# Two-layer attention trunk: MLA layer, MoBA layer, gates and layer norms

A Trainium2 kernel in Tile, and a series of changes to it. Each change is traced through the code, then its result is given.

The Python code first traces every DMA, matmul and elementwise step as an `Op` in a `Schedule`, with `preds` taken from the keyed reads and writes of each `Val`. `order` then simulates the five queues `pe`, `act`, `dve`, `pool` and `sp`, picks one eligible operation at a time, and `emit` calls the closures in that sequence under `tc.manual_schedule()`. An operation is eligible when its predecessors are out, each unborn tile it touches is next in its tag, and every user of the tile `bufs` earlier is out. Weights arrive through `raw` tiles and are split into high and low float32r tiles `wh` and `wl`, and each weight product is three matmul passes into PSUM banks tagged `s`, `pt`, `pv` and `proj`. Two attention layers with gates, output products and layer norms follow one another and write `out`.

## The inputs

The reference program's inputs, by name, type and shape:

~~~text
x: float32 [1, 256, 1024]
mla_w_in: float32 [1, 1024, 2080]
mla_q_norm: float32 [1, 768]
mla_kv_norm: float32 [1, 256]
mla_w_uq: float32 [1, 768, 1536]
mla_w_ukv: float32 [1, 256, 2048]
mla_w_o: float32 [1, 1024, 1024]
moba_w_kv: float32 [1024, 2048]
moba_w_in: float32 [1, 1024, 2048]
moba_w_o: float32 [1, 1024, 1024]
ln_g: float32 [2, 1024]
ln_b: float32 [2, 1024]
~~~

## The kernel

This version passes the check below.

~~~python
import random
import numpy as np
import concourse.bass as bass
import concourse.tile as tile
from concourse import mybir
from concourse._compat import with_exitstack
F32 = mybir.dt.float32
F32R = mybir.dt.float32r
AF = mybir.ActivationFunctionType
ALU = mybir.AluOpType
P = 128
D = 1024
S = 256
H = 16
THETA = 10000.0
LN_EPS = 1e-5
RMS_EPS = 1e-6
ALPHA = (2 * 2) ** 0.25
SCALE_A = 96.0 ** -0.5
SCALE_B = 64.0 ** -0.5
NEG = -1.0e30
GATES_FIRST = 2
RAW_BUFS = 4
HL_BUFS = 7
G_BUFS = 5
LAG = 7
PSUM_BUFS = {"s": 2, "pt": 2, "pv": 1, "proj": 3}
POOL_L = {(n, k) for n in ("vb", "kq", "ga") for k in (1, 3, 5, 7)}
OG_POOL = False
W_B = 1.0
W_I = 0.0
WINDOW = 0.0
HOLD = 0.0
NOISE = 0.0
SEED = 0
class Val:
    def __init__(self, pool, shape, dtype, tag, bufs):
        self.pool, self.shape, self.dtype, self.tag, self.bufs = pool, shape, dtype, tag, bufs
        self.t = None
        self.log = []
        self.ops = []
    def tile(self):
        if self.t is None:
            self.t = self.pool.tile(self.shape, self.dtype, tag=self.tag, name=self.tag, bufs=self.bufs)
        return self.t
    def at(self, key):
        return View(self, key, ())
    def __getitem__(self, i):
        return View(self, None, (lambda a: a[i],))
    def rearrange(self, *a, **k):
        return View(self, None, ()).rearrange(*a, **k)
    def bc(self, shape):
        return View(self, None, ()).bc(shape)
class View:
    def __init__(self, val, key, steps):
        self.val, self.key, self.steps = val, key, steps
    def _add(self, fn):
        return View(self.val, self.key, self.steps + (fn,))
    def at(self, key):
        return View(self.val, key, self.steps)
    def __getitem__(self, i):
        return self._add(lambda a: a[i])
    def rearrange(self, *x, **k):
        return self._add(lambda a: a.rearrange(*x, **k))
    def bc(self, shape):
        return self._add(lambda a: a.to_broadcast(shape))
    def f32(self):
        return self._add(lambda a: a.bitcast(F32))
    def ap(self):
        a = self.val.tile()
        for s in self.steps:
            a = s(a)
        return a
def A(x):
    if isinstance(x, View):
        return x.ap()
    return x.tile() if isinstance(x, Val) else x
class Op:
    __slots__ = ("eng", "dur", "fn", "preds", "succs", "n", "prio", "left", "ready", "end", "size")
LAT = {"pe": 200, "act": 130, "dve": 130, "pool": 130, "sp": 0}
class Schedule:
    def __init__(self):
        self.ops = []
        self.tags = {}
    def val(self, pool, shape, dtype, tag, bufs=1):
        v = Val(pool, shape, dtype, tag, bufs)
        self.tags.setdefault((id(pool), tag), []).append(v)
        return v
    def op(self, eng, dur, fn, r, w, size=0):
        o = Op()
        o.eng, o.dur, o.fn, o.n, o.size = eng, dur, fn, len(self.ops), size
        o.preds, o.succs = {}, []
        for lst, wr in ((r, False), (w, True)):
            for x in lst:
                if isinstance(x, Val):
                    x = View(x, None, ())
                if not isinstance(x, View):
                    continue
                v, k = x.val, x.key
                keep = []
                for e in v.log:
                    hit = e[0] is None or k is None or e[0] == k
                    if hit and (wr or e[2]) and e[1] is not o:
                        o.preds[e[1].n] = True
                        if wr and (k is None or e[0] == k):
                            continue
                    keep.append(e)
                keep.append((k, o, wr))
                v.log = keep
                if not v.ops or v.ops[-1] is not o:
                    v.ops.append(o)
        self.ops.append(o)
        return o
    def lat(self, a, b):
        if a.eng == b.eng:
            return 0 if a.eng in ("pe", "sp") else 60
        return LAT[a.eng]
    def order(self):
        ops = self.ops
        for o in ops:
            for p in o.preds:
                ops[p].succs.append(o)
        extra = {}
        for vals in self.tags.values():
            b = vals[0].bufs
            for i in range(len(vals) - b):
                if vals[i].ops and vals[i + b].ops:
                    for a in vals[i].ops[-2:]:
                        if a.n < vals[i + b].ops[0].n:
                            extra.setdefault(a.n, []).append(vals[i + b].ops[0])
        rnd = random.Random(SEED)
        total = len(ops)
        bl = [0.0] * total
        for o in reversed(ops):
            m = 0.0
            for s in o.succs:
                m = max(m, bl[s.n] + self.lat(o, s))
            for s in extra.get(o.n, ()):
                m = max(m, bl[s.n])
            bl[o.n] = m + o.dur + (2000 + o.size / 360 if o.eng == "sp" else 0)
            o.prio = W_B * bl[o.n] - W_I * o.n + NOISE * rnd.random()
        for o in ops:
            o.left, o.ready = len(o.preds), 0.0
        free = {e: 0.0 for e in ("pe", "act", "dve", "pool", "sp")}
        avail = {e: [] for e in free}
        done, born = {}, set()
        nexts = {k: 0 for k in self.tags}
        users = {}
        for vals in self.tags.values():
            for v in vals:
                users[id(v)] = len(v.ops)
        vend = {}
        for o in ops:
            if o.left == 0:
                avail[o.eng].append(o)
        dma = 0.0
        out = []
        while len(out) < total:
            best = None
            for e, lst in avail.items():
                fe = free[e]
                c, t0 = [], None
                for o in lst:
                    t, ok = max(fe, o.ready), True
                    for v in self.touch[o.n]:
                        if id(v) in born:
                            continue
                        k = (id(v.pool), v.tag)
                        if self.tags[k][nexts[k]] is not v:
                            ok = False
                            break
                        i = nexts[k] - v.bufs
                        if i >= 0:
                            z = done.get(id(self.tags[k][i]))
                            if z is None:
                                ok = False
                                break
                            t = max(t, z)
                    if ok:
                        c.append((t, o))
                        if t0 is None or t < t0:
                            t0 = t
                if not c:
                    continue
                pick = None
                for t, o in c:
                    if t <= t0 + WINDOW and (pick is None or (o.prio, -o.n) > (pick[1].prio, -pick[1].n)):
                        pick = (t, o)
                if HOLD:
                    end = pick[0] + pick[1].dur
                    for t, o in c:
                        if t < end and o.prio > pick[1].prio + HOLD and (t - pick[0]) < 0.5 * pick[1].dur:
                            pick = (t, o)
                if best is None or pick[0] < best[0]:
                    best = pick
            t, o = best
            e = o.eng
            avail[e].remove(o)
            for v in self.touch[o.n]:
                if id(v) not in born:
                    born.add(id(v))
                    nexts[id(v.pool), v.tag] += 1
            free[e] = t + o.dur
            o.end = t + o.dur
            if e == "sp":
                x = max(t + 1100, dma)
                dma = x + o.size / 359.0
                o.end = dma + 900
            for s in o.succs:
                s.left -= 1
                s.ready = max(s.ready, o.end + self.lat(o, s))
                if s.left == 0:
                    avail[s.eng].append(s)
            for v in self.touch[o.n]:
                users[id(v)] -= 1
                vend[id(v)] = max(vend.get(id(v), 0.0), o.end)
                if users[id(v)] == 0:
                    done[id(v)] = vend[id(v)] + 100
            out.append(o)
        self.makespan = max(o.end for o in out)
        return out
    def emit(self):
        self.touch = [[] for _ in self.ops]
        for vals in self.tags.values():
            for v in vals:
                for o in v.ops:
                    self.touch[o.n].append(v)
        for o in self.order():
            o.fn()
def _order():
    o = [("g1", k) for k in range(8)] + [("kr", 0)]
    o += [("ga", c) for c in range(GATES_FIRST)]
    o += [("qr", c) for c in range(4)] + [("kq", 0), ("kq", 1), ("uv", 0), ("uv", 1)]
    g = GATES_FIRST
    for i in range(8):
        if i + 2 < 8:
            o.append(("kq", i + 2))
        if g < 8:
            o.append(("ga", g))
            g += 1
    o += [("oa", k) for k in range(8)] + [("vb", k) for k in range(8)]
    o += [("kb", 0), ("qb", 0), ("kb", 1), ("qb", 1)]
    for i in range(8):
        if i + 2 < 8:
            o += [("kb", i + 2), ("qb", i + 2)]
        o.append(("gb", i))
    o += [("ob", k) for k in range(8)]
    return o
ORDER = _order()
@with_exitstack
def trunk(ctx, tc, xT, xtok, W, gq, gkv, lng, lnb, cosa, sina, coska, sinka, cosb, sinb, maskd, identd, out):
    nc = tc.nc
    PS = bass.MemoryType.PSUM
    cp = ctx.enter_context(tc.tile_pool(name="cp", bufs=1))
    wp = ctx.enter_context(tc.tile_pool(name="wp", bufs=1))
    tp = ctx.enter_context(tc.tile_pool(name="tp", bufs=2))
    pp = ctx.enter_context(tc.tile_pool(name="pp", bufs=2, space=PS))
    ctx.enter_context(tc.manual_schedule())
    sc = Schedule()
    def C(shape, tag, dtype=F32):
        return sc.val(cp, shape, dtype, tag)
    def T(shape, tag, bufs=2, dtype=F32):
        return sc.val(tp, shape, dtype, tag, bufs)
    def bank(tag):
        return sc.val(pp, [P, 512], F32, tag, PSUM_BUFS[tag])
    def is_ps(x):
        return isinstance(x, (View, Val)) and (x.val if isinstance(x, View) else x).pool is pp
    def dma(o, i, size, r=(), w=()):
        sc.op("sp", 450, lambda: nc.sync.dma_start(A(o), A(i)), [i], [o], size)
    def act(o, i, n, func=AF.Copy, scale=1.0, bias=0.0, accum=None):
        dur = (n + (61 if is_ps(i) else 112)) / 1.2
        dur += 93 * (accum is not None) + 93 * isinstance(scale, (View, Val)) + 93 * isinstance(bias, (View, Val))
        def go():
            if func is AF.Copy:
                nc.scalar.copy(A(o), A(i))
            elif accum is None:
                nc.scalar.activation(A(o), A(i), func, bias=A(bias), scale=A(scale))
            else:
                nc.scalar.activation(A(o), A(i), func, bias=A(bias), scale=A(scale), accum_out=A(accum))
        sc.op("act", dur, go, [i, scale, bias], [o] + ([accum] if accum is not None else []))
    def tt(o, a, b, op, n, eng="dve"):
        dur = (n + 66) / 0.96 if eng == "dve" else 140 + 2.11 * n
        e = nc.vector if eng == "dve" else nc.gpsimd
        sc.op(eng, dur, lambda: e.tensor_tensor(A(o), A(a), A(b), op=op), [a, b], [o])
    def stt(o, a, s, b, op0, op1, n):
        dur = (n + 66) / 0.96 + 60 * isinstance(s, (View, Val))
        sc.op("dve", dur, lambda: nc.vector.scalar_tensor_tensor(A(o), A(a), A(s), A(b), op0=op0, op1=op1), [a, s, b], [o])
    def ts(o, a, s1, s2, op0, op1, n, eng):
        e = nc.vector if eng == "dve" else nc.gpsimd
        dur = (n + 66) / 0.96 if eng == "dve" else 240 + 0.87 * n
        if s2 is None:
            fn = lambda: e.tensor_scalar(A(o), A(a), A(s1), None, op0=op0)
        else:
            fn = lambda: e.tensor_scalar(A(o), A(a), A(s1), s2, op0=op0, op1=op1)
        sc.op(eng, dur, fn, [a, s1], [o])
    def mms(calls, o, r, dur):
        def go():
            for (out_, lt, rh, st, sp_) in calls:
                nc.tensor.matmul(A(out_), A(lt), A(rh), start=st, stop=sp_, skip_group_check=True)
        sc.op("pe", dur, go, r, [o])
    def mm_cost(n):
        return 109 if n <= 256 else 216
    def passes(o, ah, al, bh, bl, start, stop, n, r=None):
        mms([(o, ah, bh, start, False), (o, ah, bl, False, False), (o, al, bh, False, stop)],
            o, [ah, al, bh, bl], 3 * mm_cost(n))
    def transposes(o, pairs, r):
        def go():
            for (x, y) in pairs:
                nc.tensor.transpose(A(x), A(y), A(ident))
        sc.op("pe", 108 * len(pairs), go, r + [ident], [o])
    def split(h, l, src, n, scale=None, eng="dve"):
        if scale is None:
            act(h, src, n)
            tt(l, src, h.f32(), ALU.subtract, n, eng)
        else:
            act(h, src, n, AF.Identity, scale=scale)
            stt(l, src, scale, h.f32(), ALU.mult, ALU.subtract, n)
    U = {name: u for u, name in enumerate(ORDER)}
    hls = {}
    extra = {}
    state = {"raw": 0, "hl": 0}
    raws = {}
    def load_raw():
        u = state["raw"]
        n = 768 if ORDER[u][0] == "qr" else 1024
        r = sc.val(wp, [P, 1024], F32, "raw", RAW_BUFS)
        step = 512 if u == 0 else n
        for c in range(0, n, step):
            cs = slice(c, c + step)
            dma(r[:, cs].at(c), W[u, :, cs], step * 512)
        raws[u] = r
        state["raw"] += 1
    def weights(name, k):
        u = U[name, k]
        while state["hl"] <= u:
            v = state["hl"]
            if v not in raws:
                load_raw()
            nm, kk = ORDER[v]
            n = 768 if nm == "qr" else 1024
            if nm in ("oa", "vb", "ob") and kk >= 6:
                if kk == 6:
                    extra["h"] = C([P, 2, 1024], "x_h", F32R)
                    extra["l"] = C([P, 2, 1024], "x_l", F32R)
                h, l = extra["h"][:, kk - 6].at(kk), extra["l"][:, kk - 6].at(kk)
            else:
                h = sc.val(wp, [P, 1024], F32R, "wh", HL_BUFS)[:, :]
                l = sc.val(wp, [P, 1024], F32R, "wl", HL_BUFS)[:, :]
            r = raws.pop(v)
            step = 512 if v == 0 else n
            for c in range(0, n, step):
                cs = slice(c, c + step)
                key = (kk, c)
                split(h[:, cs].at(key), l[:, cs].at(key), r[:, cs].at(c), step,
                      eng="pool" if (nm, kk) in POOL_L else "dve")
            hls[v] = (h, l, kk, 1024 if step == n else 512)
            state["hl"] += 1
        return hls[u]
    def wsl(w, c0, c1):
        h, l, kk, step = w
        key = (kk, c0 // step * step if step != 1024 else 0)
        return h[:, c0:c1].at(key), l[:, c0:c1].at(key)
    xh, xl = C([P, 8, S], "x_h", F32R), C([P, 8, S], "x_l", F32R)
    xraw = C([P, 8, S], "big_h")
    def load_x(c):
        dma(xraw[:, 2 * c:2 * c + 2, :].at(c), xT[:, 2 * c:2 * c + 2, :], 1024 * 256)
        split(xh[:, 2 * c:2 * c + 2, :].at(c), xl[:, 2 * c:2 * c + 2, :].at(c), xraw[:, 2 * c:2 * c + 2, :].at(c), 512)
    def const(src, shape, name, rows=None):
        t = C(shape, name)
        dma(t if rows is None else t[rows], src, shape[-1] * 4 * shape[0])
        return t
    load_x(0)
    weights("g1", 0)
    ones, eps_r, mhalf = C([P, 1], "ones"), C([P, 1], "eps"), C([P, 1], "mhalf")
    for t, val in ((ones, 1.0), (eps_r, RMS_EPS), (mhalf, -0.5)):
        sc.op("dve", 60, lambda t=t, val=val: nc.vector.memset(A(t), val), [], [t])
    load_x(1)
    weights("g1", 1)
    load_x(2)
    weights("g1", 2)
    load_x(3)
    def xs(k):
        return xh[:, k, :].at(k // 2), xl[:, k, :].at(k // 2)
    def chunk(o, w, c0, rhs, ks):
        for i, k in enumerate(ks):
            ah, al = rhs(k)
            h, l = wsl(w, c0 + i * P, c0 + (i + 1) * P)
            passes(o, h, l, ah, al, i == 0, i == len(ks) - 1, S)
    def token_products(name, nk, lhs, tags, lag, done, split_last=False):
        banks = [None, None]
        n1 = nk * (2 if split_last else 1)
        for i in range(max(nk, n1 + lag)):
            for tok in range(2):
                j = i - lag * tok
                if not 0 <= j < (n1 if tok else nk):
                    continue
                if j == 0:
                    banks[tok] = [bank(t) for t in tags[tok]]
                k = j % nk
                w = weights(name, k)
                halves = (j // nk,) if tok and split_last else (0, 1)
                for hf in halves:
                    h, l = wsl(w, hf * 512, hf * 512 + 512)
                    ah, al = lhs(k, tok)
                    passes(banks[tok][hf][:, :], ah, al, h, l, k == 0, k == nk - 1, 512)
                if j == (n1 if tok else nk) - 1:
                    done(tok, banks[tok])
    g1 = [bank("s"), bank("s"), bank("pt"), bank("pt")]
    ch, cl = C([P, 8, S], "act_h", F32R), C([P, 8, S], "act_l", F32R)
    def ckv(k):
        return ch[:, k, :].at(k), cl[:, k, :].at(k)
    def cq(k):
        return ch[:, 2 + k, :].at(2 + k), cl[:, 2 + k, :].at(2 + k)
    for k in range(8):
        w = weights("g1", k)
        for c in range(8):
            h, l = wsl(w, c * P, (c + 1) * P)
            a, b = xs(k)
            passes(g1[c // 2][:, (c % 2) * S:(c % 2) * S + S], h, l, a, b, k == 0 and c % 2 == 0, k == 7, S)
        if k == 0:
            gqs = const(gq, [P, 6], "gqs")
            gkvs = const(gkv, [P, 2], "gkvs")
            ident = const(identd, [P, P], "ident")
            kas = C([P, 2, S], "lng")
            dma(kas[64:128, 0, :], coska, 64 * 1024)
            dma(kas[64:128, 1, :], sinka, 64 * 1024)
            masks = const(maskd, [P, S], "masks")
            cosas = const(cosa, [P, S], "cosas")
            sinas = const(sina, [P, S], "sinas")
            cosbs = const(cosb, [P, S], "cosbs")
            sinbs = const(sinb, [P, S], "sinbs")
    def square(b):
        sq = T([P, 512], "t512")
        act(sq, g1[b], 512, AF.Square)
        return sq
    def row_power(sq, n, name):
        ss = bank("proj")
        for t in range(2):
            mms([(ss[:, t:t + 1], sq[:, c * S + t * P:c * S + (t + 1) * P], ones, c == 0, c == 1) for c in range(2)],
                ss, [sq, ones], 430)
        r = C([P, 2], name)
        act(r, ss[:, 0:2], 2, AF.Identity, scale=1.0 / n, bias=eps_r)
        tt(r, r, mhalf.bc([P, 2]), ALU.pow, 230, "pool")
        return r
    kvsq = square(0)
    for j in range(6):
        b, c = 1 + j // 2, j % 2
        h, l = cq(j)
        split(h, l, g1[b][:, c * S:(c + 1) * S], S, scale=gqs[:, j:j + 1])
    rk = row_power(kvsq, 256, "rk")
    kr_ps = bank("pv")
    chunk(kr_ps[:, :S], weights("kr", 0), 0, xs, range(8))
    rbp = bank("proj")
    for t in range(2):
        mms([(rbp[:, t * P:(t + 1) * P], rk[:, t:t + 1].bc([P, P]), ident, True, True)], rbp, [rk, ident], 325)
    rb = C([P, S], "lnb")
    act(rb, rbp[:, :S], S)
    for c in range(2):
        t = T([P, S], "t256")
        stt(t, g1[0][:, c * S:(c + 1) * S], gkvs[:, c:c + 1], rb, ALU.mult, ALU.mult, S)
        h, l = ckv(c)
        split(h, l, t, S)
    Gs = {}
    def gate(name, j, rhs):
        ps = bank("proj")
        chunk(ps[:, :S], weights(name, j), 0, rhs, range(8))
        t = T([P, S], "t256")
        act(t, ps[:, :S], S, AF.Tanh, scale=0.5)
        g = T([P, S], "G", G_BUFS)
        stt(g, t, 1.0, ps[:, :S], ALU.add, ALU.mult, S)
        Gs[j] = g
    for j in range(GATES_FIRST):
        gate("ga", j, xs)
    qsq = C([P, 512], "lnb")
    for b in range(1, 4):
        sq = square(b)
        if b == 1:
            first = sq
        else:
            tt(qsq, first if b == 2 else qsq, sq, ALU.add, 512, "pool")
    KQ = [C([P, 2, 2, 2, S], "kq%d" % j, F32R) for j in range(2)]
    t1, t2 = T([P, S], "t256"), T([P, S], "t256")
    tt(t1[64:96, :], kr_ps[64:96, :S], kas[64:96, 0, :], ALU.mult, S)
    tt(t2[64:96, :], kr_ps[96:128, :S], kas[96:128, 1, :], ALU.mult, S)
    tt(t1[64:96, :], t1[64:96, :], t2[64:96, :], ALU.add, S)
    for j in range(2):
        for s in range(2):
            key = ("kr", s)
            split(KQ[j][64:96, 0, s, 0, :].at(key), KQ[j][64:96, 0, s, 1, :].at(key), t1[64:96, :], S)
    QR = []
    for g in range(2):
        ps = bank("proj")
        for ab in range(2):
            chunk(ps[:, ab * S:(ab + 1) * S], weights("qr", 2 * g + ab), 0, cq, range(6))
        p3 = ps.rearrange("p (a b) -> p a b", b=S)
        t1, t2 = T([P, 2, S], "t512"), T([P, 2, S], "t512b")
        tt(t1, p3, cosas[:, None, :].bc([P, 2, S]), ALU.mult, 512)
        tt(t2, p3, sinas[:, None, :].bc([P, 2, S]), ALU.mult, 512)
        qr = C([P, 2, 2, S], "m%d" % g, F32R)
        for ab in range(2):
            tt(t1[:, ab, :].at(ab) if False else t1[:, ab, :], t1[:, ab, :], t2[:, 1 - ab, :], ALU.add if ab else ALU.subtract, S, "pool")
        split(qr[:, :, 0, :].at(0), qr[:, :, 1, :].at(1), t1, 512)
        QR.append(qr)
    def kq_mla(p):
        w = weights("kq", p)
        ps = bank("proj")
        chunk(ps[:, :S], w, 0, ckv, range(2))
        chunk(ps[:, S:], w, 2 * P, cq, range(6))
        kq = KQ[p % 2]
        p3 = ps.rearrange("p (a b) -> p a b", b=S)
        for s in range(2):
            split(kq[0:64, :, s, 0, :].at(("n", s)), kq[0:64, :, s, 1, :].at(("n", s)), p3[64 * s:64 * s + 64], 512)
        g, q4 = p // 4, p % 4
        for s in range(2):
            r0 = 32 * q4 + 16 * s
            for ab in range(2):
                dma(kq[64 + 16 * ab:80 + 16 * ab, 1, s].at(("r", s, ab)).f32(), QR[g][r0:r0 + 16, ab].f32(), 32768)
    def scores(heads, keys, scale):
        es = []
        for (kh, kl, qh, ql), kk in zip(heads, keys):
            ps = bank("s")
            for o0, n, q0 in ((0, S, P), (S, P, 0)):
                o = ps[:, o0:o0 + n]
                a, b, c, d = (x.at(None) for x in (qh[:, q0:q0 + P], ql[:, q0:q0 + P], kh[:, 0:n], kl[:, 0:n]))
                mms([(o, a, c, True, False), (o, a, d, False, False), (o, b, c, False, True)], o, [k for k in kk], 3 * 109)
            e = T([P, 384], "e", 3)
            st = T([P, 6], "st", 4)
            for b, (o0, n) in enumerate(((0, S), (S, P))):
                cs = slice(o0, o0 + n)
                def ttr(e=e, ps=ps, st=st, b=b, cs=cs, n=n):
                    nc.vector.tensor_tensor_reduce(
                        A(e[:, cs]), A(ps[:, cs]), A(masks[:, S - n:]), scale=A(scale[b]), scalar=3.0e38,
                        op0=ALU.add, op1=ALU.min, accum_out=A(st[:, b:b + 1]))
                sc.op("dve", (n + 66) / 0.96 + 70, ttr, [ps, masks, scale[b]], [e.at(b), st.at(b)])
                act(e[:, cs].at(b), e[:, cs].at(b), n, AF.Exp, scale=-1.0, bias=st[:, b:b + 1].at(b), accum=st[:, 2 + b:3 + b].at(b))
            sc.op("dve", 80, lambda st=st: nc.vector.reciprocal(A(st[:, 4:6]), A(st[:, 2:4])), [st], [st.at(2)])
            for b, (o0, n) in enumerate(((0, S), (S, P))):
                cs = slice(o0, o0 + n)
                ts(e[:, cs].at(b), e[:, cs].at(b), st[:, 4 + b:5 + b].at(2), 0.5, ALU.mult, ALU.mult, n, "pool")
            es.append(e)
        return es
    def transp(es):
        r = []
        for e in es:
            pt = bank("pt")
            transposes(pt, [(pt[:, i * P:(i + 1) * P], e[:, c0:c0 + P]) for i, c0 in enumerate((S, 0, P))], [e])
            th, tl = T([P, 384], "pth", 3, F32R), T([P, 384], "ptl", 3, F32R)
            split(th[:, :], tl[:, :], pt[:, :384], 384)
            r.append((th, tl))
        return r
    def values(p, pts, Vt, ogh, ogl):
        ps = bank("pv")
        oa, ob = T([P, S], "oa"), T([P, S], "ob")
        for s in range(2):
            th, tl = pts[s]
            c = s * S
            hf = (2 * p + s) // 8
            v0, v1 = Vt[:, 0, 2 * p + s, :].at((0, hf)), Vt[:, 1, 2 * p + s, :].at((1, hf))
            mms([(ps[:, c:c + S], v0, th[:, 0:S], True, False), (ps[:, c + P:c + S], v1, th[:, S:S + P], False, False)],
                ps, [v0, v1, th], 218)
            mms([(ps[:, c:c + S], v0, tl[:, 0:S], False, False), (ps[:, c + P:c + S], v1, tl[:, S:S + P], False, True)],
                ps, [v0, v1, tl], 218)
        for s in range(2):
            c = s * S
            rs = slice(64 * s, 64 * s + 64)
            act(ob[rs, :].at(s), ps[64:128, c:c + S], S)
            tt(oa[rs, :].at(s), ps[0:64, c:c + S], ob[rs, :].at(s), ALU.add, S)
        tt(oa, oa, Gs.pop(p), ALU.mult, S, "pool")
        split(ogh[:, p, :].at(p), ogl[:, p, :].at(p), oa, S, eng="pool" if OG_POOL else "dve")
    def value_evac(Vt, banks, tok):
        for hf in range(2):
            src = banks[hf].rearrange("p (a b) -> p a b", b=64)
            hs = slice(8 * hf, 8 * hf + 8)
            split(Vt[:, tok, hs, 0:64].at((tok, hf)), Vt[:, tok, hs, 64:128].at((tok, hf)), src, 512)
    def attention(heads, kq, gates, scale, Vt, ogh, ogl):
        prev = None
        for i in range(8):
            hd, keys = heads(i)
            es = scores(hd, keys, scale)
            if i + 2 < 8:
                kq(i + 2)
            gates(i)
            if prev is not None:
                values(i - 1, prev, Vt, ogh, ogl)
            prev = transp(es)
        values(7, prev, Vt, ogh, ogl)
    def heads_mla(p):
        kq = KQ[p % 2]
        hd = [tuple(kq[0:96, j, s, t, :] for j in (0, 1) for t in (0, 1)) for s in range(2)]
        keys = [[kq.at(("n", s)), kq.at(("kr", s)), kq.at(("r", s, 0)), kq.at(("r", s, 1))] for s in range(2)]
        return hd, keys
    ogh, ogl = C([P, 8, S], "big_h", F32R), C([P, 8, S], "big_l", F32R)
    kq_mla(0)
    kq_mla(1)
    V = C([P, 2, H, P], "V", F32R)
    def lhs_kv(k, tok):
        return tuple(t[:, k, tok * P:(tok + 1) * P].at(k) for t in (ch, cl))
    token_products("uv", 2, lhs_kv, (("proj", "proj"), ("proj", "proj")), 2, lambda tok, bk: value_evac(V, bk, tok))
    sca = row_power(qsq, 768, "sca")
    ts(sca, sca, -SCALE_A, None, ALU.mult, None, 2, "pool")
    def gates_a(i):
        if i + GATES_FIRST < 8:
            gate("ga", i + GATES_FIRST, xs)
    attention(heads_mla, kq_mla, gates_a, [sca[:, 1:2], sca[:, 0:1]], V, ogh, ogl)
    def load_ln(layer):
        gb, bb = C([P, D], "lng"), C([P, D], "lnb")
        dma(gb, lng[layer:layer + 1, :].to_broadcast([P, D]), 4096 * P)
        dma(bb, lnb[layer:layer + 1, :].to_broadcast([P, D]), 4096 * P)
        return gb, bb
    def layer_norm(banks, res, z, gb, bb):
        st, mv = T([P, 2, 6], "bst"), T([P, 4], "mv")
        cols = [slice(0, 512), slice(512, 1024)]
        for hf, cs in enumerate(cols):
            stt(z[:, cs].at(hf), res[:, cs].at(hf if res is z else None), ALPHA, banks[hf], ALU.mult, ALU.add, 512)
            sc.op("dve", 600, lambda hf=hf, cs=cs: nc.vector.bn_stats(A(st[:, hf, :]), A(z[:, cs])), [z.at(hf)], [st.at(hf)])
        sc.op("dve", 80, lambda: nc.vector.bn_aggr(A(mv[:, 0:2]), A(st)), [st], [mv.at(0)])
        ts(mv[:, 2:3].at(1), mv[:, 1:2].at(0), LN_EPS, None, ALU.add, None, 1, "dve")
        tt(mv[:, 3:4].at(2), mv[:, 2:3].at(1), mhalf, ALU.pow, 150, "pool")
        for hf, cs in enumerate(cols):
            stt(z[:, cs].at(hf), z[:, cs].at(hf), mv[:, 0:1].at(0), gb[:, cs], ALU.subtract, ALU.mult, 512)
        for hf, cs in enumerate(cols):
            stt(z[:, cs].at(hf), z[:, cs].at(hf), mv[:, 3:4].at(2), bb[:, cs], ALU.mult, ALU.add, 512)
    def lhs_of(th, tl):
        return lambda k, tok: tuple(t[:, k, tok * P:(tok + 1) * P].at(k) for t in (th, tl))
    x1h, x1l = C([P, 8, S], "act_h", F32R), C([P, 8, S], "act_l", F32R)
    gb, bb = load_ln(0)
    x1 = [C([P, D], "m%d" % t) for t in range(2)]
    def finish_a(tok, bk):
        xt = sc.val(wp, [P, 1024], F32, "raw", RAW_BUFS)
        dma(xt, xtok[:, tok, :], 4096 * P)
        layer_norm(bk, xt, x1[tok], gb, bb)
        for q in range(2):
            pt = bank("pt")
            transposes(pt, [(pt[:, i * P:(i + 1) * P], x1[tok][:, (4 * q + i) * P:(4 * q + i + 1) * P]) for i in range(4)],
                       [x1[tok].at(q)])
            src = pt.rearrange("p (a b) -> p a b", b=P)
            key = (q, tok)
            cs = slice(tok * P, (tok + 1) * P)
            split(x1h[:, 4 * q:4 * q + 4, cs].at(key), x1l[:, 4 * q:4 * q + 4, cs].at(key), src, 512)
    def lhs_x1(k, tok):
        return tuple(t[:, k, tok * P:(tok + 1) * P].at((k // 4, tok)) for t in (x1h, x1l))
    def x1s(k):
        return x1h[:, k, :], x1l[:, k, :]
    token_products("oa", 8, lhs_of(ogh, ogl), (("proj", "proj"), ("s", "s")), LAG, finish_a)
    VB = C([P, 2, H, P], "V", F32R)
    token_products("vb", 8, lhs_x1, (("proj", "proj"), ("pv", "proj")), LAG, lambda tok, bk: value_evac(VB, bk, tok))
    gb, bb = load_ln(1)
    kqb = {}
    def kq_moba(p):
        ps = bank("proj")
        chunk(ps[:, :S], weights("kb", p), 0, x1s, range(8))
        chunk(ps[:, S:], weights("qb", p), 0, x1s, range(8))
        p3 = ps.rearrange("p (a b) -> p a b", b=S)
        t1, rot = T([P, 2, S], "t512"), T([P, 2, S], "t512b")
        tt(t1, p3, cosbs[:, None, :].bc([P, 2, S]), ALU.mult, 512)
        for a in range(4):
            s = a ^ 1
            act(rot[32 * a:32 * a + 32].at(a), p3[32 * s:32 * s + 32], 512)
        tt(rot, rot, sinbs[:, None, :].bc([P, 2, S]), ALU.mult, 512, "pool")
        tt(t1, t1, rot, ALU.add, 512, "pool")
        kq = C([P, 2, 2, 2, S], "kq%d" % (p % 2), F32R)
        split(kq[:, :, 0, 0, :].at(0), kq[:, :, 0, 1, :].at(1), t1, 512)
        kqb[p] = kq
    def heads_moba(p):
        kq = kqb.pop(p)
        hd = [tuple(kq[64 * s:64 * s + 64, j, 0, t, :] for j in (0, 1) for t in (0, 1)) for s in range(2)]
        return hd, [[kq], [kq]]
    ogh2, ogl2 = C([P, 8, S], "big_h", F32R), C([P, 8, S], "big_l", F32R)
    kq_moba(0)
    kq_moba(1)
    attention(heads_moba, kq_moba, lambda i: gate("gb", i, x1s), [-SCALE_B, -SCALE_B], VB, ogh2, ogl2)
    def finish_b(tok, bk):
        layer_norm(bk, x1[tok], x1[tok], gb, bb)
        for hf in range(2):
            cs = slice(512 * hf, 512 * hf + 512)
            dma(out[tok][:, cs], x1[tok][:, cs].at(hf), 2048 * P)
    token_products("ob", 8, lhs_of(ogh2, ogl2), (("proj", "proj"), ("s", "s")), LAG, finish_b, True)
    sc.emit()
    trunk.model = sc
def _tables(dim):
    inv = (np.float32(THETA) ** (-np.arange(0, dim, 2, dtype=np.float32) / np.float32(dim))).astype(np.float32)
    ang = np.arange(S, dtype=np.float32)[:, None] * inv[None, :]
    return np.cos(ang).astype(np.float32).T, np.sin(ang).astype(np.float32).T
def _units(a):
    w_in = a["mla_w_in"][0]
    uq = a["mla_w_uq"][0].reshape(768, H, 96)
    ukv = a["mla_w_ukv"][0].reshape(256, H, 128)
    wkv, win = a["moba_w_kv"], a["moba_w_in"][0]
    def feat(w):
        k = w.shape[0] // P
        return w.reshape(k, P, w.shape[1]).transpose(1, 0, 2).reshape(P, -1)
    g1 = np.concatenate([w_in[:, 768:1024], w_in[:, :768]], axis=1)
    kr = w_in[:, 1024:1056]
    kr = np.concatenate([kr, kr[:, 16:], kr[:, :16]], axis=1)
    kr = np.concatenate([kr, kr], axis=1)
    gate = w_in[:, 1056:]
    uv = ukv[:, :, 64:].reshape(256, 1024)
    woa, wob, wv = a["mla_w_o"][0], a["moba_w_o"][0], wkv[:, 1024:]
    def rows(w, k):
        return w[k * P:(k + 1) * P]
    def cols(w, c):
        return feat(w[:, c * P:(c + 1) * P])
    def unit(name, i):
        if name == "qr":
            g, ab = divmod(i, 2)
            r = feat(uq[:, 8 * g:8 * g + 8, 64 + 16 * ab:80 + 16 * ab].reshape(768, P))
            return np.concatenate([r, r[:, :256]], axis=1)
        if name == "kq":
            k = ukv[:, 2 * i:2 * i + 2, :64].reshape(256, P)
            q = uq[:, 2 * i:2 * i + 2, :64].reshape(768, P)
            return np.concatenate([feat(k), feat(q)], axis=1)
        return {
            "g1": lambda: rows(g1, i), "kr": lambda: feat(kr), "ga": lambda: cols(gate, i),
            "uv": lambda: rows(uv, i), "oa": lambda: rows(woa, i), "vb": lambda: rows(wv, i),
            "kb": lambda: cols(wkv, i), "qb": lambda: cols(win, i),
            "gb": lambda: cols(win, 8 + i), "ob": lambda: rows(wob, i),
        }[name]()
    units = [unit(n, i) for n, i in ORDER]
    return np.ascontiguousarray(np.stack(units))
def kernel(**inputs):
    import concourse.bacc as bacc
    from concourse.bass_utils import run_bass_kernel_spmd
    a = {k: np.asarray(v) for k, v in inputs.items()}
    x = a["x"][0]
    ca, sa = _tables(32)
    cb, sb = _tables(64)
    tri = np.where(np.arange(P)[None, :] <= np.arange(P)[:, None], 0.0, NEG).astype(np.float32)
    arrays = {
        "xT": x.T.reshape(8, P, S).transpose(1, 0, 2),
        "xtok": x.reshape(2, P, D).transpose(1, 0, 2),
        "W": _units(a),
        "gq": a["mla_q_norm"][0].reshape(6, P).T,
        "gkv": a["mla_kv_norm"][0].reshape(2, P).T,
        "lng": a["ln_g"],
        "lnb": a["ln_b"],
        "cosa": np.tile(ca, (8, 1)),
        "sina": np.tile(sa, (8, 1)),
        "coska": np.concatenate([ca, ca, ca, ca], axis=0),
        "sinka": np.concatenate([-sa, sa, -sa, sa], axis=0),
        "cosb": np.tile(cb, (4, 1)),
        "sinb": np.concatenate([-sb, sb, -sb, sb], axis=0),
        "mask": np.concatenate([np.zeros((P, P), np.float32), tri], axis=1),
        "ident": np.eye(P, dtype=np.float32),
    }
    arrays = {k: np.ascontiguousarray(v, dtype=np.float32) for k, v in arrays.items()}
    nc = bacc.Bacc("TRN2", target_bir_lowering=False, num_devices=1)
    args = [nc.dram_tensor("in_" + k, v.shape, F32, kind="ExternalInput").ap() for k, v in arrays.items()]
    args.append(nc.dram_tensor("out_0", (2, P, D), F32, kind="ExternalOutput").ap())
    with tile.TileContext(nc) as tc:
        trunk(tc, *args)
    r = run_bass_kernel_spmd(nc, [{"in_" + k: v for k, v in arrays.items()}], core_ids=[0])
    return r.results[0]["out_0"].reshape(1, S, D)
~~~

## The check

Each version is built for the chip and then run in the instruction-level simulator with its race detector on. The run must end, and the outputs must be finite and agree with the reference within bounds. A version can fail by a data race (a PSUM bank conflict among them), a semaphore race, a deadlock, NaN or inf, wrong values, a read of memory that it has not written, or a refusal by the build. The simulator fills memory that was never written with NaN and refuses most reads of bytes that still belong to an earlier tile. Tile gives a tile its slot at its first write; tiles of one tag take their slots in the order in which the code first writes them, while other ready work may be reordered; a deadlock over slots is found when the kernel is built.

## Change 1, to the kernel above

~~~diff
--- before.py
+++ after.py
@@ -28,9 +28,10 @@
 POOL_L = {(n, k) for n in ("vb", "kq", "ga") for k in (1, 3, 5, 7)}
 OG_POOL = False
 W_B = 1.0
-W_I = 0.0
+W_I = 1000.0
 WINDOW = 0.0
-HOLD = 0.0
+HOLD = 1.0
+HOLD_F = 0.2
 NOISE = 0.0
 SEED = 0
 class Val:
@@ -76,7 +77,7 @@
         return x.ap()
     return x.tile() if isinstance(x, Val) else x
 class Op:
-    __slots__ = ("eng", "dur", "fn", "preds", "succs", "n", "prio", "left", "ready", "end", "size")
+    __slots__ = ("eng", "dur", "fn", "preds", "succs", "n", "prio", "left", "ready", "end", "size", "cnt", "tag", "start")
 LAT = {"pe": 200, "act": 130, "dve": 130, "pool": 130, "sp": 0}
 class Schedule:
     def __init__(self):
@@ -86,9 +87,9 @@
         v = Val(pool, shape, dtype, tag, bufs)
         self.tags.setdefault((id(pool), tag), []).append(v)
         return v
-    def op(self, eng, dur, fn, r, w, size=0):
+    def op(self, eng, dur, fn, r, w, size=0, cnt=1, tag=""):
         o = Op()
-        o.eng, o.dur, o.fn, o.n, o.size = eng, dur, fn, len(self.ops), size
+        o.eng, o.dur, o.fn, o.n, o.size, o.cnt, o.tag = eng, dur, fn, len(self.ops), size, cnt, tag
         o.preds, o.succs = {}, []
         for lst, wr in ((r, False), (w, True)):
             for x in lst:
@@ -189,7 +190,7 @@
                 if HOLD:
                     end = pick[0] + pick[1].dur
                     for t, o in c:
-                        if t < end and o.prio > pick[1].prio + HOLD and (t - pick[0]) < 0.5 * pick[1].dur:
+                        if t < end and o.prio > pick[1].prio + HOLD and (t - pick[0]) < HOLD_F * pick[1].dur:
                             pick = (t, o)
                 if best is None or pick[0] < best[0]:
                     best = pick
@@ -201,6 +202,7 @@
                     born.add(id(v))
                     nexts[id(v.pool), v.tag] += 1
             free[e] = t + o.dur
+            o.start = t
             o.end = t + o.dur
             if e == "sp":
                 x = max(t + 1100, dma)
@@ -225,7 +227,8 @@
             for v in vals:
                 for o in v.ops:
                     self.touch[o.n].append(v)
-        for o in self.order():
+        self.out = self.order()
+        for o in self.out:
             o.fn()
 def _order():
     o = [("g1", k) for k in range(8)] + [("kr", 0)]
@@ -277,14 +280,14 @@
                 nc.scalar.activation(A(o), A(i), func, bias=A(bias), scale=A(scale))
             else:
                 nc.scalar.activation(A(o), A(i), func, bias=A(bias), scale=A(scale), accum_out=A(accum))
-        sc.op("act", dur, go, [i, scale, bias], [o] + ([accum] if accum is not None else []))
+        sc.op("act", dur, go, [i, scale, bias], [o] + ([accum] if accum is not None else []), tag=str((n, is_ps(i), str(func)[-6:], isinstance(scale, (View, Val)), accum is not None)))
     def tt(o, a, b, op, n, eng="dve"):
         dur = (n + 66) / 0.96 if eng == "dve" else 140 + 2.11 * n
         e = nc.vector if eng == "dve" else nc.gpsimd
-        sc.op(eng, dur, lambda: e.tensor_tensor(A(o), A(a), A(b), op=op), [a, b], [o])
+        sc.op(eng, dur, lambda: e.tensor_tensor(A(o), A(a), A(b), op=op), [a, b], [o], tag=str(("tt", n, str(op)[-5:], is_ps(a))))
     def stt(o, a, s, b, op0, op1, n):
         dur = (n + 66) / 0.96 + 60 * isinstance(s, (View, Val))
-        sc.op("dve", dur, lambda: nc.vector.scalar_tensor_tensor(A(o), A(a), A(s), A(b), op0=op0, op1=op1), [a, s, b], [o])
+        sc.op("dve", dur, lambda: nc.vector.scalar_tensor_tensor(A(o), A(a), A(s), A(b), op0=op0, op1=op1), [a, s, b], [o], tag=str(("stt", n, isinstance(s, (View, Val)), is_ps(a), is_ps(b))))
     def ts(o, a, s1, s2, op0, op1, n, eng):
         e = nc.vector if eng == "dve" else nc.gpsimd
         dur = (n + 66) / 0.96 if eng == "dve" else 240 + 0.87 * n
@@ -292,12 +295,12 @@
             fn = lambda: e.tensor_scalar(A(o), A(a), A(s1), None, op0=op0)
         else:
             fn = lambda: e.tensor_scalar(A(o), A(a), A(s1), s2, op0=op0, op1=op1)
-        sc.op(eng, dur, fn, [a, s1], [o])
+        sc.op(eng, dur, fn, [a, s1], [o], tag="ts%d" % n)
     def mms(calls, o, r, dur):
         def go():
             for (out_, lt, rh, st, sp_) in calls:
                 nc.tensor.matmul(A(out_), A(lt), A(rh), start=st, stop=sp_, skip_group_check=True)
-        sc.op("pe", dur, go, r, [o])
+        sc.op("pe", dur, go, r, [o], cnt=len(calls), tag="mm%d" % dur)
     def mm_cost(n):
         return 109 if n <= 256 else 216
     def passes(o, ah, al, bh, bl, start, stop, n, r=None):
@@ -307,7 +310,7 @@
         def go():
             for (x, y) in pairs:
                 nc.tensor.transpose(A(x), A(y), A(ident))
-        sc.op("pe", 108 * len(pairs), go, r + [ident], [o])
+        sc.op("pe", 108 * len(pairs), go, r + [ident], [o], cnt=len(pairs), tag="tr%d" % len(pairs))
     def split(h, l, src, n, scale=None, eng="dve"):
         if scale is None:
             act(h, src, n)
~~~

The change gives trace order a heavy weight in `o.prio`, turns on `HOLD` with a new fraction `HOLD_F`, and stores `cnt`, `tag` and `start` on each `Op`. Two things are to be checked: whether `order` under these priorities always finds an operation whose tiles have free slots, and whether the new `Op` fields stay out of the dependencies and the emitted instructions.

In `order` an operation reaches `avail` only with `left` at 0. It joins `c` only when each unborn tile it touches is next in its tag and `done` has the tile `v.bufs` earlier. Both the plain `pick` and the `HOLD` loop draw from `c`, so `o.prio` and `HOLD_F` rank eligible operations and admit none. Consider the unemitted operation with the lowest `n`. Its `preds` have lower numbers. Tracing starts a tile only after the last use of the tile `bufs` before it: `transp(es)` closes both `e` tiles of a pair before the next `scores`, at most four of five `G` tiles live, and `token_products` holds six of seven `wh` slots. That operation is therefore in `c`, and the emitted sequence never needs a later instruction to free a slot.

`cnt`, `tag` and `start` are listed in `__slots__` and assigned, and no line reads them from an `Op`. The `v.tag` in `order` belongs to `Val`. `preds` come from `r` and `w` alone, `dma` still passes `size` as sixth argument, and the closures are unchanged.

Verdict: it passes the check.

Result: the version passed the check.

## Change 2, to the kernel above

~~~diff
--- before.py
+++ after.py
@@ -76,7 +76,7 @@
         return x.ap()
     return x.tile() if isinstance(x, Val) else x
 class Op:
-    __slots__ = ("eng", "dur", "fn", "preds", "succs", "n", "prio", "left", "ready", "end", "size")
+    __slots__ = ("eng", "dur", "fn", "preds", "succs", "allocs", "n", "prio", "left", "ready", "end", "size")
 LAT = {"pe": 200, "act": 130, "dve": 130, "pool": 130, "sp": 0}
 class Schedule:
     def __init__(self):
@@ -89,7 +89,7 @@
     def op(self, eng, dur, fn, r, w, size=0):
         o = Op()
         o.eng, o.dur, o.fn, o.n, o.size = eng, dur, fn, len(self.ops), size
-        o.preds, o.succs = {}, []
+        o.preds, o.succs, o.allocs = {}, [], []
         for lst, wr in ((r, False), (w, True)):
             for x in lst:
                 if isinstance(x, Val):
@@ -107,6 +107,8 @@
                     keep.append(e)
                 keep.append((k, o, wr))
                 v.log = keep
+                if not v.ops:
+                    o.allocs.append(v)
                 if not v.ops or v.ops[-1] is not o:
                     v.ops.append(o)
         self.ops.append(o)
@@ -143,7 +145,7 @@
             o.left, o.ready = len(o.preds), 0.0
         free = {e: 0.0 for e in ("pe", "act", "dve", "pool", "sp")}
         avail = {e: [] for e in free}
-        done, born = {}, set()
+        slots = {k: [0.0] * v[0].bufs for k, v in self.tags.items()}
         nexts = {k: 0 for k in self.tags}
         users = {}
         for vals in self.tags.values():
@@ -162,20 +164,12 @@
                 c, t0 = [], None
                 for o in lst:
                     t, ok = max(fe, o.ready), True
-                    for v in self.touch[o.n]:
-                        if id(v) in born:
-                            continue
+                    for v in o.allocs:
                         k = (id(v.pool), v.tag)
-                        if self.tags[k][nexts[k]] is not v:
+                        if self.tags[k][nexts[k]] is not v or not slots[k]:
                             ok = False
                             break
-                        i = nexts[k] - v.bufs
-                        if i >= 0:
-                            z = done.get(id(self.tags[k][i]))
-                            if z is None:
-                                ok = False
-                                break
-                            t = max(t, z)
+                        t = max(t, min(slots[k]))
                     if ok:
                         c.append((t, o))
                         if t0 is None or t < t0:
@@ -196,10 +190,12 @@
             t, o = best
             e = o.eng
             avail[e].remove(o)
-            for v in self.touch[o.n]:
-                if id(v) not in born:
-                    born.add(id(v))
-                    nexts[id(v.pool), v.tag] += 1
+            for v in o.allocs:
+                k = (id(v.pool), v.tag)
+                slots[k].remove(min(slots[k]))
+                nexts[k] += 1
+                while nexts[k] < len(self.tags[k]) and not self.tags[k][nexts[k]].ops:
+                    nexts[k] += 1
             free[e] = t + o.dur
             o.end = t + o.dur
             if e == "sp":
@@ -215,7 +211,7 @@
                 users[id(v)] -= 1
                 vend[id(v)] = max(vend.get(id(v), 0.0), o.end)
                 if users[id(v)] == 0:
-                    done[id(v)] = vend[id(v)] + 100
+                    slots[(id(v.pool), v.tag)].append(vend[id(v)] + 100)
             out.append(o)
         self.makespan = max(o.end for o in out)
         return out
@@ -421,7 +417,7 @@
             gqs = const(gq, [P, 6], "gqs")
             gkvs = const(gkv, [P, 2], "gkvs")
             ident = const(identd, [P, P], "ident")
-            kas = C([P, 2, S], "lng")
+            kas = T([P, 2, S], "t512")
             dma(kas[64:128, 0, :], coska, 64 * 1024)
             dma(kas[64:128, 1, :], sinka, 64 * 1024)
             masks = const(maskd, [P, S], "masks")
@@ -453,7 +449,7 @@
     rbp = bank("proj")
     for t in range(2):
         mms([(rbp[:, t * P:(t + 1) * P], rk[:, t:t + 1].bc([P, P]), ident, True, True)], rbp, [rk, ident], 325)
-    rb = C([P, S], "lnb")
+    rb = T([P, S], "t256")
     act(rb, rbp[:, :S], S)
     for c in range(2):
         t = T([P, S], "t256")
@@ -471,7 +467,7 @@
         Gs[j] = g
     for j in range(GATES_FIRST):
         gate("ga", j, xs)
-    qsq = C([P, 512], "lnb")
+    qsq = T([P, 512], "t512b")
     for b in range(1, 4):
         sq = square(b)
         if b == 1:
~~~

The change charges each tile's slot to the operation that holds it in `o.allocs`, tracks free slots in `slots`, and moves `kas`, `rb` and `qsq` to rotating tags. Two things are to be checked: whether the operation holding a tile in `o.allocs` is emitted before every other that touches it, and whether `t512`, `t256` and `t512b` can keep these three until their last reads without blocking later tiles.

In `scores` the reduction for `b` 0 is traced first on `e`, so it alone has `e` and `st` in `o.allocs`. The one for `b` 1 writes `e.at(b)` and `st.at(b)` under key 1, which does not hit key 0, and both only read `ps`. Their matmul predecessors are the same. With `slots` for `e` empty, `b` 0 gets `ok = False`, while `b` 1 has nothing to check and goes out as the first write of `e`.

The moved tiles close no circle. `kas` ends with two `kr_ps` products that need no `t512` tile after `kvsq`, `rb` ends with two `stt`, and `qsq` leaves one `t512b` slot for each `t2` in turn.

Let heads h to h+2 hold the three `e` slots. The DVE stream reaches the `b` 1 reduction of h+3 and waits for h. Tile h frees after its transposes, which need a `pt` bank. Both `pt` banks hold h-2 and h-1, and the older frees after the `ALU.subtract` of `split`, which stands behind the reduction on DVE. DVE waits for `e`, `e` for `pt`, `pt` for DVE. The `raw` splits queued there stall too.

Verdict: it deadlocks.

Result: the version deadlocked.

~~~text
DeadlockException: Deadlock detected!
Tile e_1589 (needed by I-1591, InstCustomDveAnt from kernel.py::527) is waiting for a slot of tag 'e' (without tag= or offset=, a tile's tag is its name) of pool 'tp' (bufs=3); all of that tag's slots are held by e_1464, e_1515, e_1540.
Tile raw_1631 (needed by I-1632, InstDMACopy from kernel.py::265) is waiting for a slot of tag 'raw' (without tag= or offset=, a tile's tag is its name) of pool 'wp' (bufs=4); all of that tag's slots are held by raw_1233, raw_1357, raw_1518, raw_1583.
Tile pt_1647 (needed by I-1648, InstMatmult from kernel.py::305) is waiting for a slot of tag 'pt' (without tag= or offset=, a tile's tag is its name) of pool 'pp' (bufs=2); all of that tag's slots are held by pt_1488, pt_1525.
[cut]
~~~

## Change 3, on top of change 1

~~~diff
--- before.py
+++ after.py
@@ -20,8 +20,8 @@
 SCALE_B = 64.0 ** -0.5
 NEG = -1.0e30
 GATES_FIRST = 2
-RAW_BUFS = 4
-HL_BUFS = 7
+RAW_BUFS = 5
+HL_BUFS = 6
 G_BUFS = 5
 LAG = 7
 PSUM_BUFS = {"s": 2, "pt": 2, "pv": 1, "proj": 3}
@@ -38,6 +38,7 @@
     def __init__(self, pool, shape, dtype, tag, bufs):
         self.pool, self.shape, self.dtype, self.tag, self.bufs = pool, shape, dtype, tag, bufs
         self.t = None
+        self.bank = tag in PSUM_BUFS
         self.log = []
         self.ops = []
     def tile(self):
@@ -101,9 +102,10 @@
                 keep = []
                 for e in v.log:
                     hit = e[0] is None or k is None or e[0] == k
-                    if hit and (wr or e[2]) and e[1] is not o:
+                    clash = v.bank and e[1].eng != eng
+                    if (clash or hit and (wr or e[2])) and e[1] is not o:
                         o.preds[e[1].n] = True
-                        if wr and (k is None or e[0] == k):
+                        if wr and not v.bank and (k is None or e[0] == k):
                             continue
                     keep.append(e)
                 keep.append((k, o, wr))
@@ -154,7 +156,7 @@
         for o in ops:
             if o.left == 0:
                 avail[o.eng].append(o)
-        dma = 0.0
+        dma, warm = 0.0, 3400.0
         out = []
         while len(out) < total:
             best = None
@@ -201,9 +203,13 @@
                 if id(v) not in born:
                     born.add(id(v))
                     nexts[id(v.pool), v.tag] += 1
-            free[e] = t + o.dur
+            dur = o.dur
+            if e == "pe" and warm > 0:
+                dur += min(dur, warm)
+                warm -= dur
+            free[e] = t + dur
             o.start = t
-            o.end = t + o.dur
+            o.end = t + dur
             if e == "sp":
                 x = max(t + 1100, dma)
                 dma = x + o.size / 359.0
~~~

The change sets `RAW_BUFS` to 5 and `HL_BUFS` to 6, orders accesses by different engines to one PSUM tile, and models a slow PE start. Two things are to be checked: whether the `preds` added by `clash` close no cycle with the waits for slots, and whether six `wh` and `wl` slots plus `x_h` and `x_l` suffice for `token_products` at `LAG` 7.

`clash` adds `e[1].n` from `v.log`, and that log holds only operations traced earlier. A slot wait asks for `done` of the tile `bufs` back, whose users are also traced before the new tile's first one: each head's `s` bank is filled and reduced before the next head's, and `transp` splits each `pt` bank at once. Every edge thus runs from a lower `n` to a higher one. The unemitted operation with the lowest `n` is always in `c`, so no cycle exists. The new edges also put ACT and DVE reads of one bank in order, which the Trainium skill's PSUM page counts as a collision when they coincide. `warm` only lengthens modelled PE times.

In `token_products` at `i` 7, token 0 reads unit 7 and token 1 reads unit 0, so eight units live. Units 0 to 5 fill six `wh` and `wl` slots, and units 6 and 7 share the `[P, 2, 1024]` tiles `x_h` and `x_l`. The last reader of `xh`, `gate("ga", 7, xs)`, is traced before `oa` 6. Unit `vb` 0 is asked for only after `oa` ends. The weight pool shrinks from 72 to 68 KiB per partition.

Verdict: it passes the check.

Result: the version passed the check.

## Change 4, to the kernel above

~~~diff
--- before.py
+++ after.py
@@ -20,17 +20,18 @@
 SCALE_B = 64.0 ** -0.5
 NEG = -1.0e30
 GATES_FIRST = 2
-RAW_BUFS = 4
-HL_BUFS = 7
+RAW_BUFS = 5
+HL_BUFS = 6
 G_BUFS = 5
 LAG = 7
 PSUM_BUFS = {"s": 2, "pt": 2, "pv": 1, "proj": 3}
 POOL_L = {(n, k) for n in ("vb", "kq", "ga") for k in (1, 3, 5, 7)}
 OG_POOL = False
 W_B = 1.0
-W_I = 0.0
+W_I = 1000.0
 WINDOW = 0.0
-HOLD = 0.0
+HOLD = 1.0
+HOLD_F = 0.5
 NOISE = 0.0
 SEED = 0
 class Val:
@@ -189,7 +190,7 @@
                 if HOLD:
                     end = pick[0] + pick[1].dur
                     for t, o in c:
-                        if t < end and o.prio > pick[1].prio + HOLD and (t - pick[0]) < 0.5 * pick[1].dur:
+                        if t < end and o.prio > pick[1].prio + HOLD and (t - pick[0]) < HOLD_F * pick[1].dur:
                             pick = (t, o)
                 if best is None or pick[0] < best[0]:
                     best = pick
~~~

The change sets `RAW_BUFS` to 5 and `HL_BUFS` to 6, weights trace order in `o.prio`, and enables `HOLD` with `HOLD_F` at 0.5. Two things are to be checked: whether six `wh` and `wl` slots plus `x_h` and `x_l` cover the weights that `token_products` keeps live at `LAG` 7, and whether every operation chosen under `HOLD` has its predecessors emitted and its slots free.

With `LAG` 7, token 0 reads unit `i` and token 1 reads unit `i - 7`, so at `i` 7 the units 0 to 7 are all live. `weights` sends `kk >= 6` to `x_h` and `x_l`, each with room for two units, and units 0 to 5 take exactly six `wh` and six `wl` slots. `vb` 0 is requested after the last `oa` step, and the last `ob` pass, which walks the eight units twice for token 1, is followed by no unit. `xh` ends with `gate("ga", 7, xs)`, before `oa` 6. The pool takes 5 × 4 + 12 × 4 = 68 KiB per partition, against 72 before.

Candidates in `c` have `left` at 0 and, for each unborn tile, `done` of the tile `v.bufs` back. The `HOLD` loop scans that same `c`, so replacing `pick` cannot choose an operation whose predecessors or slots are missing. `c` cannot be empty on every queue: the lowest-numbered unemitted operation has all earlier ones out, and tracing finishes a slot's old tile before it starts the new one. `W_I` only reranks `c`. The emitted sequence frees each slot before its next owner's first write.

Verdict: it passes the check.

Result: the version passed the check.

## Change 5, on top of change 4

~~~diff
--- before.py
+++ after.py
@@ -20,8 +20,8 @@
 SCALE_B = 64.0 ** -0.5
 NEG = -1.0e30
 GATES_FIRST = 2
-RAW_BUFS = 5
-HL_BUFS = 6
+RAW_BUFS = 4
+HL_BUFS = 7
 G_BUFS = 5
 LAG = 7
 PSUM_BUFS = {"s": 2, "pt": 2, "pv": 1, "proj": 3}
@@ -31,13 +31,14 @@
 W_I = 1000.0
 WINDOW = 0.0
 HOLD = 1.0
-HOLD_F = 0.5
+HOLD_F = 0.2
 NOISE = 0.0
 SEED = 0
 class Val:
     def __init__(self, pool, shape, dtype, tag, bufs):
         self.pool, self.shape, self.dtype, self.tag, self.bufs = pool, shape, dtype, tag, bufs
         self.t = None
+        self.bank = tag in PSUM_BUFS
         self.log = []
         self.ops = []
     def tile(self):
~~~

The change returns `RAW_BUFS` to 4 and `HL_BUFS` to 7, lowers `HOLD_F` to 0.2, and gives `Val` a `bank` attribute. Two things are to be checked: whether the order chosen with the smaller `HOLD_F` always leaves an operation whose slots can be had, and whether the `wh`, `wl` and `raw` tiles of these counts fit in SBUF beside the other pools.

`HOLD_F` appears in one comparison inside `for t, o in c:`, and `c` contains only operations with `left` at 0 whose unborn tiles are next in their tags with `done` set for the tile `bufs` back. A smaller fraction lets fewer members of `c` displace `pick`. The lowest-numbered unemitted operation is always a member, because its `preds` and the users of the tile it replaces have lower numbers. With seven `wh` slots `token_products` holds six of them for units 0 to 5, with 6 and 7 in `x_h` and `x_l`. One of the `raw` tiles is written and split in one go per unit. Every emitted write therefore follows the last use of its slot's old tile.

The weight pool needs 4 × 4 KiB for `raw` and 14 × 4 KiB for `wh` and `wl`, 72 KiB per partition. Pool `cp` takes 101.5 KiB and `tp` 32.5 KiB, with about half a KiB of small tiles, about 206.5 KiB in sum. The Trainium skill's SBUF page gives about 208 KiB usable on trn2. `bank` as an attribute is set but read by no line.

Verdict: it passes the check.

Result: the version passed the check.

## Change 6, to the kernel above

~~~diff
--- before.py
+++ after.py
@@ -76,7 +76,7 @@
         return x.ap()
     return x.tile() if isinstance(x, Val) else x
 class Op:
-    __slots__ = ("eng", "dur", "fn", "preds", "succs", "n", "prio", "left", "ready", "end", "size")
+    __slots__ = ("eng", "dur", "fn", "preds", "succs", "allocs", "n", "prio", "left", "ready", "end", "size")
 LAT = {"pe": 200, "act": 130, "dve": 130, "pool": 130, "sp": 0}
 class Schedule:
     def __init__(self):
@@ -89,7 +89,7 @@
     def op(self, eng, dur, fn, r, w, size=0):
         o = Op()
         o.eng, o.dur, o.fn, o.n, o.size = eng, dur, fn, len(self.ops), size
-        o.preds, o.succs = {}, []
+        o.preds, o.succs, o.allocs = {}, [], []
         for lst, wr in ((r, False), (w, True)):
             for x in lst:
                 if isinstance(x, Val):
@@ -107,6 +107,8 @@
                     keep.append(e)
                 keep.append((k, o, wr))
                 v.log = keep
+                if not v.ops:
+                    o.allocs.append(v)
                 if not v.ops or v.ops[-1] is not o:
                     v.ops.append(o)
         self.ops.append(o)
@@ -143,7 +145,7 @@
             o.left, o.ready = len(o.preds), 0.0
         free = {e: 0.0 for e in ("pe", "act", "dve", "pool", "sp")}
         avail = {e: [] for e in free}
-        done, born = {}, set()
+        done = {}
         nexts = {k: 0 for k in self.tags}
         users = {}
         for vals in self.tags.values():
@@ -162,9 +164,7 @@
                 c, t0 = [], None
                 for o in lst:
                     t, ok = max(fe, o.ready), True
-                    for v in self.touch[o.n]:
-                        if id(v) in born:
-                            continue
+                    for v in o.allocs:
                         k = (id(v.pool), v.tag)
                         if self.tags[k][nexts[k]] is not v:
                             ok = False
@@ -196,10 +196,9 @@
             t, o = best
             e = o.eng
             avail[e].remove(o)
-            for v in self.touch[o.n]:
-                if id(v) not in born:
-                    born.add(id(v))
-                    nexts[id(v.pool), v.tag] += 1
+            for v in o.allocs:
+                k = (id(v.pool), v.tag)
+                nexts[k] += 1
             free[e] = t + o.dur
             o.end = t + o.dur
             if e == "sp":
~~~

The change drops the `born` set, so that slot checks and the advance of `nexts` happen only for the tiles an operation holds in `o.allocs`. Two things are to be checked: whether the first operation traced on a tile is also the first emitted on it when keyed views leave several independent, and whether each tag's tiles are first written in order, after `done` of the tile `bufs` earlier.

In `scores` the loop over `b` traces a reduction that writes `e.at(0)` and `st.at(0)`, then one that writes `e.at(1)` and `st.at(1)`. Their keys never hit, `ps` is only read, and both wait for the same matmuls. `o.allocs` of the first holds `e` and `st`, and of the second nothing. When `done` lacks the tile three earlier, the first is refused with `ok = False`, and the second enters `c` as soon as its scores are ready. The first traced operation is not the first emitted one.

So an `e` tile's first write precedes `done` of the tile `bufs` earlier. Let heads h, h+1, h+2 own the three slots while the DVE stream meets the `b` 1 reduction of h+3. It waits for h, which frees after its transposes into a `pt` bank. Both banks belong to h-2 and h-1, and the older is freed by the `ALU.subtract` of `split`, which needs the ACT copy first and is emitted after the reduction. `tc.manual_schedule()` keeps each engine's instructions in the emitted order, so the subtraction stays behind. DVE waits for `e`, `e` for `pt`, and `pt` for DVE. The `raw` splits queue there too.

Verdict: it deadlocks.

Result: the version deadlocked.

~~~text
DeadlockException: Deadlock detected!
Tile e_1587 (needed by I-1589, InstCustomDveAnt from kernel.py::530) is waiting for a slot of tag 'e' (without tag= or offset=, a tile's tag is its name) of pool 'tp' (bufs=3); all of that tag's slots are held by e_1464, e_1515, e_1540.
Tile raw_1683 (needed by I-1684, InstDMACopy from kernel.py::268) is waiting for a slot of tag 'raw' (without tag= or offset=, a tile's tag is its name) of pool 'wp' (bufs=4); all of that tag's slots are held by raw_1248, raw_1357, raw_1518, raw_1581.
Tile pt_1626 (needed by I-1627, InstMatmult from kernel.py::308) is waiting for a slot of tag 'pt' (without tag= or offset=, a tile's tag is its name) of pool 'pp' (bufs=2); all of that tag's slots are held by pt_1488, pt_1525.
[cut]
~~~
